# A change to a kernel

A Trainium2 kernel in Tile. Each change is traced through the code before it is run; then its result is given, and at the end why.

## The inputs

From the reference program:

~~~python
D_MODEL = 1024
BATCH = 1
SEQ = 1024
DEPTH = 4
DEC_BATCH = 8
DEC_SEQ = 4
PAST_LEN = 4096
PAGE_SIZE = 128
N_MIXERS = 3
N_LAYERS_A = (DEPTH + 2) // 3
N_LAYERS_B = (DEPTH + 1) // 3
N_LAYERS_C = DEPTH // 3
D_CONV = D_MODEL
CONV_A_WIDTH = 3
N_HEADS = 16
HEAD_DIM = D_MODEL // N_HEADS
N_KV = 2
HPG = N_HEADS // N_KV
D_ATT = N_HEADS * HEAD_DIM
CMP_BLOCK = 32
SLC_BLOCK = 64
CMP_PER_SLC = SLC_BLOCK // CMP_BLOCK
TOP_N = 16
N_LOCAL = 2
WINDOW = 512
Q_BLOCK = 32
NEG_INF = -1e30
FORCE = 1e9
D_RNN = D_MODEL
N_RG_BLOCKS = 4
RG_BLOCK = D_RNN // N_RG_BLOCKS
CONV_C_WIDTH = 4
RG_C = 8.0
ALPHA = (2 * DEPTH) ** 0.25
BETA = (8 * DEPTH) ** -0.25
LN_EPS = 1e-5
kernel_name = 'hybrid_conv_nsa_rglru_deepnorm_step'
~~~

The reference program's inputs, by name, type and shape:

~~~text
x_prompt: float32 [1, 1024, 1024]
x_sample: float32 [8, 4, 1024]
cache_nsa_kv: float32 [1, 320, 128, 4, 2, 64]
cache_nsa_win: float32 [1, 8, 512, 2, 2, 64]
state_conv_a: float32 [2, 8, 2, 1024]
state_lru_h: float32 [1, 8, 1024]
state_lru_conv: float32 [1, 8, 3, 1024]
page_table: int32 [8, 32]
ln_g: float32 [4, 1024]
ln_b: float32 [4, 1024]
a_w_in: float32 [2, 1024, 4096]
a_conv_w: float32 [2, 3, 1024]
a_w_out: float32 [2, 1024, 1024]
b_w_in: float32 [1, 1024, 2864]
b_w_cmp: float32 [1, 2, 32, 2, 64]
b_w_out: float32 [1, 1024, 1024]
c_w_in: float32 [1, 1024, 2048]
c_conv_w: float32 [1, 4, 1024]
c_conv_b: float32 [1, 1024]
c_w_a: float32 [1, 4, 256, 256]
c_b_a: float32 [1, 1024]
c_w_x: float32 [1, 4, 256, 256]
c_b_x: float32 [1, 1024]
c_lam: float32 [1, 1024]
c_w_out: float32 [1, 1024, 1024]
~~~

## The kernel

This version passes the check below. Parts that the changes do not touch are left out, as marked.

~~~python
from contextlib import ExitStack
import numpy as np
import concourse.bass as bass
import concourse.tile as tile
from concourse import mybir
F32 = mybir.dt.float32
F32R = mybir.dt.float32r
I32 = mybir.dt.int32
AF = mybir.ActivationFunctionType
ALU = mybir.AluOpType
AX = mybir.AxisListType
PSUM = bass.MemoryType.PSUM
DRAM = bass.MemoryType.DRAM
P = 128
D = 1024
NCH = 8
TP = 1024
TS = 32
T = TP + TS
TC = 352
NB, NT = 8, 4
PAST = 4096
ALPHA = 8 ** 0.25
EPS = 1e-5
BIG = 1e33
LNW = 2112
def shape_constants():
    f = np.float32
    p = np.arange(P)[:, None]
    out = {}
    a = np.arange(1024)[None] - 896
    posm = np.where(a <= p, a - p, -BIG).astype(f)
    w = np.arange(640)[None] - 512
    posw = np.where((w <= p) & (p - w < 512), w - p, -BIG).astype(f)
    c = 32 * (np.arange(60)[None] - 28) + 31
    posc = np.where(c <= p, c - p, -BIG).astype(f)
    out["posm"] = -np.concatenate([posc, posm, posw], 1)
    out["eb"] = (np.arange(60)[None] == 28 + p // 32).astype(f)
    out["m31"] = (p >= 31).astype(f)
    out["idxb"] = ((p % 4) * 8 + np.arange(8)[None]).astype(f)
    r = np.arange(P)
    s, g, t, h = r // 64, r // 32 % 2, r // 8 % 4, r % 8
    slope = (f(2.0) ** (f(-8.0) * (np.arange(1, 17).astype(f)) / f(16))).astype(f)
    srow = slope[g * 8 + h][:, None]
    n = np.arange(128)[None]
    tt = t[:, None]
    out["srow"] = srow
    out["cb"] = (srow * (PAST + tt - (32 * n + 31)).astype(f)).astype(f)
    out["di"] = (PAST + tt - 32 * n).astype(f)
    key = r[:, None] // 8 == r[None] // 8
    out["gs"] = key.astype(f)
    out["fold"] = (r[:, None] % 64 == np.arange(64)[None]).astype(f)
    ntm = np.zeros((P, 4, TS), f)
    for pr in range(4):
        kb, kt = np.arange(TS) // 4, np.arange(TS) % 4
        ok = (kb[None] == 2 * pr + s[:, None]) & (kt[None] <= tt)
        ntm[:, pr] = np.where(ok, srow * (tt - kt[None]), BIG)
    out["ntm"] = ntm.reshape(P, -1)
    u = 4 * np.arange(128)[None, None] + np.arange(4)[None, :, None]
    dist = 512 + tt[:, :, None] - u
    wb = np.where(dist < 512, srow[:, :, None] * dist, BIG).astype(f)
    out["wb"] = wb.reshape(P, 512)
    sel = np.zeros((P, 4, P), f)
    for pr in range(4):
        for row in range(P):
# ... lines 66 to 73 left out
CST, COLS = shape_constants()
SLOPES = (np.float32(2.0) ** (np.float32(-8.0) * (np.arange(1, 17).astype(np.float32)) / np.float32(16))).astype(np.float32)
R_G, R_B, R_CA, R_CC, R_CB, R_BA, R_BX, R_LAM, R_SA, R_SC, R_H = 0, 4, 8, 14, 18, 19, 20, 21, 22, 54, 78
NROWS = 86
class Trunk:
    def __init__(self, ctx, tc, io):
        self.ctx, self.tc, self.nc, self.io = ctx, tc, tc.nc, io
    def pool(self, name, bufs, stack=None, **kw):
        return (stack or self.ctx).enter_context(self.tc.tile_pool(name=name, bufs=bufs, **kw))
    def setup(self):
        nc = self.nc
        self.cp = self.pool("const", 1)
        self.wp = self.pool("w", 3)
        self.bp = self.pool("big", 17)
        self.dp = self.pool("scratch", 1, space=DRAM)
        self.pre = {}
        self.idf = self.cp.tile([P, P], F32, name="idf")
        from concourse.masks import make_identity
        make_identity(nc, self.idf)
        self.ones_m = self.cp.tile([P, P], F32, name="ones_m")
        nc.vector.memset(self.ones_m, 1.0 / D)
    def work(self, stack, nws, ncc):
        self.nwork = getattr(self, "nwork", 0) + 1
        self.ws = self.pool(f"ws{self.nwork}", nws, stack) if nws else None
        self.cc = self.pool(f"c{self.nwork}", ncc, stack)
    def small(self, stack):
        self.nsmall = getattr(self, "nsmall", 0) + 1
        return self.pool(f"l{self.nsmall}", 1, stack)
    def xt(self, dt=F32R, w=LNW):
        return self.bp.tile([P, w], dt, name="x", tag="big")
    def big(self, dt=F32, w=LNW):
        return self.bp.tile([P, w], dt, name="big", tag="big")
    def wsl(self, w=1088, dt=F32):
        return self.ws.tile([P, w], dt, name="ws", tag="ws")
    def ct(self, w=512, dt=F32):
        return self.cc.tile([P, w], dt, name="c", tag="c")
    def cst(self, name, dst):
        a, b = COLS[name]
        self.nc.sync.dma_start(dst, self.io["cst"][:, a:b])
    def params(self, pm):
        nc, io = self.nc, self.io
        self.PT = self.cp.tile([P, NCH, NROWS], F32, name="PT")
        st = self.wsl()
        for r, n, name in ((R_G, 4, "ln_g"), (R_B, 4, "ln_b"), (R_CA, 6, "a_conv_w"), (R_CC, 4, "c_conv_w"), (R_CB, 1, "c_conv_b"),
# ... lines 118 to 120 left out
            if len(a.shape) == 3:
                a = a.rearrange("a b c -> (a b) c")
            if len(a.shape) == 4:
                a = a.rearrange("a b d c -> (a b d) c")
            nc.sync.dma_start(st[r:r + n, 0:D], a)
        for h in range(2):
            ps = pm.tile([P, 4, P], F32, name="aux", tag="aux")
            for k in range(4):
                c = 4 * h + k
                nc.tensor.transpose(ps[:, k, 0:NROWS], st[0:NROWS, c * P:(c + 1) * P], self.idf[0:NROWS, 0:NROWS])
            nc.vector.tensor_copy(self.PT[:, 4 * h:4 * h + 4, :], ps[:, :, 0:NROWS])
    def par(self, c, r):
        return self.PT[:, c, r:r + 1]
    def split(self, hi, lo, src, eng_hi="act", eng_lo="dve"):
        nc = self.nc
        if eng_hi == "act":
            nc.scalar.copy(hi, src)
        else:
            nc.vector.tensor_copy(hi, src)
        e = nc.vector if eng_lo == "dve" else nc.gpsimd
        e.tensor_sub(lo, src, hi.bitcast(F32))
    def get_w(self, key, fn):
        if key not in self.pre:
            self.pre[key] = fn()
        return self.pre.pop(key)
    def fetch(self, items):
        for key, fn in items:
            self.pre[key] = fn()
    def load_w(self, src, lo="dve", small=False):
        nc = self.nc
        if small:
            w = self.wp.tile([P, LNW], F32R, name="w", tag="w")[:, 0:2048].rearrange("p (a k f) -> p a k f", a=2, k=8)
            for i in range(2):
                st = self.ct(512).rearrange("p (k f) -> p k f", k=4)
                nc.sync.dma_start(st, src[512 * i:512 * i + 512].rearrange("(k p) f -> p k f", p=P))
                self.split(w[:, 0, 4 * i:4 * i + 4], w[:, 1, 4 * i:4 * i + 4], st, "act", lo)
            return w
        st = self.wsl(1024).rearrange("p (k f) -> p k f", k=8)
        nc.sync.dma_start(st, src.rearrange("(k p) f -> p k f", p=P))
        w = self.wp.tile([P, LNW], F32R, name="w", tag="w")[:, 0:2048].rearrange("p (a k f) -> p a k f", a=2, k=8)
        self.split(w[:, 0], w[:, 1], st, "act", lo)
        return w
    def dense(self, ps, w, X, j):
        for _ in self.dense_steps(ps, w, X, slice(j * TC, (j + 1) * TC)):
            pass
    def dense_steps(self, ps, w, X, sl):
        n = 0
        for k in range(NCH):
            xh, xl = X[k][:, 0, sl], X[k][:, 1, sl]
            for a, b in ((w[:, 0, k], xh), (w[:, 0, k], xl), (w[:, 1, k], xh)):
                self.nc.tensor.matmul(ps, a, b, start=n == 0, stop=n == 23)
                n += 1
            if k % 2:
                yield
    def view2(self, t):
        return t[:, 0:2 * T].rearrange("p (a n) -> p a n", a=2)
    def mm(self, pm):
        return pm.tile([P, 512], F32, name="mm", tag="mm")
    def aux(self, pm, dt=F32):
        return pm.tile([P, 512], dt, name="aux", tag="aux")
    def load_x(self, pm):
        nc, io = self.nc, self.io
        X = [self.view2(self.xt()) for _ in range(NCH)]
        toks = [(i * P, P) for i in range(8)] + [(TP, TS)]
        tiles = []
        for i, (t0, n) in enumerate(toks):
# ... lines 187 to 193 left out
        for grp in (toks[0:3], toks[3:6], toks[6:9]):
# ... lines 195 to 201 left out
    def out_phase(self, pm, wsrc, U, X, ln, lp, res=None, spill=None, final=None, nxt=()):
# ... lines 203 to 207 left out
        stat = lp.tile([P, 3, 24], F32, name="stat")
        W = {}
        order = [(c, j) for c in range(5) for j in range(3)] + [(c, j) for j in range(3) for c in (5, 6, 7)]
        PIECES = ((0, 0), (P, 0), (224, 32))
        def norm(j):
# ... lines 213 to 229 left out
            RB = []
# ... lines 231 to 288 left out
    def put_rows(self, pm, SC, n, dests):
        nc = self.nc
        rows = self.wsl(D)
        for h in range(2):
            ps = self.aux(pm)
            for k in range(4):
                nc.tensor.transpose(ps[0:n, k * P:(k + 1) * P], SC[:, 4 * h + k, 0:n], self.idf)
            nc.vector.tensor_copy(rows[0:n, h * 512:(h + 1) * 512], ps[0:n, :])
        for a, b, dst in dests:
            nc.sync.dma_start(dst, rows[a:b, 0:D])
    def layer_a(self, pm, a, X, lp, side=None):
        nc, io = self.nc, self.io
        stt = nc.vector.scalar_tensor_tensor
        win = io["a_w_in"][a]
        U = [None] * NCH
        SC = lp.tile([P, NCH, 36], F32, name="SC")
# ... lines 305 to 356 left out
    def first_a(self, a):
        win = self.io["a_w_in"][a]
        return [(("a", a, w, 0), lambda w=w: self.load_w(win[:, w * D:w * D + P])) for w in (0, 2, 3)]
    def softplus(self, lp):
        nc = self.nc
        t = lp.tile([P, 12, NCH], F32, name="sp")
        lam = self.PT[:, :, R_LAM]
        x, n, r, e, f, c, m, acc = (t[:, i] for i in range(8))
# ... lines 365 to 400 left out
    def layer_c(self, pm, X, lp):
        nc, io = self.nc, self.io
        stt = nc.vector.scalar_tensor_tensor
        win = io["c_w_in"][0]
        SC = lp.tile([P, NCH, 36], F32, name="SC")
        sp, hb = self.softplus(lp)
        U = [None] * NCH
        def conv_in(n):
            ucs = []
            for c in (2 * n, 2 * n + 1):
                W = self.get_w(("c", c), lambda: self.load_w(win[:, c * P:(c + 1) * P]))
# ... lines 412 to 441 left out
        def gates(n, ucs):
# ... lines 443 to 445 left out
            wax = self.wp.tile([P, LNW], F32R, name="w", tag="w")[:, 0:2048].rearrange("p (a w k f) -> p a w k f", a=2, w=2, k=2)
# ... lines 447 to 491 left out
        def gate_out(n, h2):
            for i in range(2):
                c = 2 * n + i
                W = self.load_w(win[:, D + c * P:D + (c + 1) * P])
# ... lines 496 to 506 left out
        prev = None
# ... lines 508 to 517 left out
    def first_c(self):
        win = self.io["c_w_in"][0]
        return [(("c", c), lambda c=c: self.load_w(win[:, c * P:(c + 1) * P])) for c in (0, 1)]
# ... lines 521 to 524 left out
        state = {}
# ... lines 526 to 544 left out
    def cache_setup(self):
        nc, io = self.nc, self.io
        self.raw = self.dp.tile([NB, P, 32, 256], F32, name="raw")
        self.kcd = self.dp.tile([P, NB, 256], F32, name="kcd")
        pt = self.cp.tile([P, NB], I32, name="pt")
        src = io["page_table"].rearrange("b p -> p b")
        for q in range(4):
            nc.sync.dma_start(pt[q::4, :], src)
        ptf, ix = self.cp.tile([P, NB], F32, name="ptf"), self.cp.tile([P, NB], F32, name="ix")
        nc.vector.tensor_copy(ptf, pt)
        self.cst("idxb", ix)
        idf, idx = self.cp.tile([P, NB, 8], F32, name="idf8"), self.cp.tile([P, NB, 8], I32, name="idx8")
# ... lines 557 to 562 left out
    def compress_part(self, b0):
        nc, io = self.nc, self.io
        acc = self.wsl(1024).rearrange("p (b f) -> p b f", b=4)
        for jg in range(8):
# ... lines 567 to 570 left out
            for b in range(b0, b0 + 4):
                G = self.big()[:, 0:2048]
# ... lines 573 to 587 left out
    def kv_weights(self, half, k2):
        nc = self.nc
        c0, nw = D + 384 * half, 384 + 48 * half
        pool, tag = (self.wp, "w") if k2 < 3 else (self.bp, "big")
        w = pool.tile([P, LNW], F32R, name=tag, tag=tag)[:, 0:4 * nw].rearrange("p (a k f) -> p a k f", a=2, k=2)
        st = self.wsl(2 * nw).rearrange("p (k f) -> p k f", k=2)
        nc.sync.dma_start(st, self.io["b_w_in"][0][k2 * 256:(k2 + 1) * 256, c0:c0 + nw].rearrange("(k p) f -> p k f", p=P))
        self.split(w[:, 0], w[:, 1], st, "act", "dve")
        return w
    def first_b(self):
        win = self.io["b_w_in"][0]
        return [(("q", c), lambda c=c: self.load_w(win[:, c * P:(c + 1) * P])) for c in range(3)]
    def q_stack(self, q, ps, c, sl, n):
        nc = self.nc
        g = c // 4
        rh, rl = slice(64 * g, 64 * g + 64), slice(64 - 64 * g, 128 - 64 * g)
        for hl in range(2):
            sc = -0.125 / float(SLOPES[2 * c + hl])
            src = ps[64 * hl:64 * hl + 64, 0:n]
            nc.scalar.activation(q[rh, hl, sl], src, AF.Copy, scale=sc)
            nc.vector.scalar_tensor_tensor(out=q[rl, hl, sl], in0=src, scalar=sc, in1=q[rh, hl, sl].bitcast(F32), op0=ALU.mult, op1=ALU.subtract)
    def q_tile(self):
        return self.big(F32R)[:, 0:2048].rearrange("p (a n) -> p a n", a=2)
    def b_queries(self, pm, X, bs):
        nc = self.nc
        win = self.io["b_w_in"][0]
        QS = bs.tile([P, NCH, TS], F32, name="QS")
        q0 = self.q_tile()
        for c in range(NCH):
            W = self.get_w(("q", c), lambda: self.load_w(win[:, c * P:(c + 1) * P]))
# ... lines 618 to 628 left out
    def b_project(self, pm, X, bs, ds, side):
        nc, io = self.nc, self.io
        K = [self.big(F32R).rearrange("p (g n) -> p g n", g=2) for _ in range(2)]
        KL = self.big(F32R).rearrange("p (b n) -> p b n", b=2)
        V = [self.big(F32R)[:, 0:2048].rearrange("p (g t f) -> p g t f", g=2, t=8) for _ in range(2)]
        VC = bs.tile([32, 2, P], F32R, name="VC")
        KN = ds.tile([P, 2, 2, TS], F32R, name="KN")
        VN = ds.tile([32, 2, 2, P], F32R, name="VN")
        G = bs.tile([P, 8, 48], F32, name="G")
        GS = ds.tile([P, 48], F32, name="GSm")
# ... lines 639 to 641 left out
        eb = ds.tile([P, 60], F32, name="eb")
        self.cst("eb", eb)
        m31 = ds.tile([P, 1], F32, name="m31")
# ... lines 645 to 650 left out
        def put_k(br, ps, g0, n):
            off = 32 if br == 0 else 0
            for g in range(2):
                kd = K[br]
                r0, r1 = slice(64 * g, 64 * g + 64), slice(64 - 64 * g, 128 - 64 * g)
                sl = slice(g0, g0 + n)
                nc.scalar.copy(kd[r0, g, sl], ps[r0, 0:n])
                nc.scalar.copy(kd[r1, g, sl], ps[r0, 0:n])
                nc.vector.tensor_sub(KL[r0, br, sl], ps[r0, 0:n], kd[r0, g, sl].bitcast(F32))
        for half in range(2):
# ... lines 661 to 733 left out
    def scores(self, ps, QB, ks, pr, n):
        m = 0
        for s in range(2):
            kh, kl = ks[s]
            for a, k in ((0, kh), (0, kl), (1, kh)):
                self.nc.tensor.matmul(ps[:, 0:n], QB[:, a, 2 * pr + s], k, start=m == 0, stop=m == 5)
                m += 1
    def decode_gates(self, pm, B, bs):
        nc = self.nc
        ghm = bs.tile([P, 16], F32, name="ghm")
# ... lines 744 to 746 left out
        gm = bs.tile([32, 48], F32, name="gm")
        nc.vector.tensor_copy(gm, B["GS"][96:128])
        GR = bs.tile([P, 4, 3], F32, name="GR")
# ... lines 750 to 762 left out
    def decode_prepare(self, pm, QS, bs):
        nc, io = self.nc, self.io
        ts = nc.vector.tensor_scalar
        srow = bs.tile([P, 1], F32, name="srow")
# ... lines 767 to 769 left out
        QB = self.big(F32R)[:, 0:2048].rearrange("p (a b m) -> p a b m", a=2, b=NB)
# ... lines 771 to 786 left out
        PC, DM = pcd[:, 0], pcd[:, 1]
        st = bs.tile([P, 4, 24], F32, name="dst")
# ... lines 789 to 819 left out
    def decode_scores(self, pm, B, bs, pr, out):
        nc, io, Dc = self.nc, self.io, self.Dc
        QB, GR, KN = Dc["QB"], Dc["GR"], B["KN"]
        st = bs.tile([P, 32], F32, name="st", tag="st", bufs=2)
        SN = bs.tile([P, 96], F32, name="SN", tag="SN", bufs=2)
# ... lines 825 to 827 left out
        def keys(srcs):
            k = self.wp.tile([P, LNW], F32R, name="w", tag="w")[:, 0:2048].rearrange("p (s a n) -> p s a n", s=2, a=2)
            for s in range(2):
                tp = self.aux(pm)
                for i in range(4):
                    nc.tensor.transpose(tp[:, i * P:(i + 1) * P], srcs[s][i], self.idf)
                self.split(k[:, s, 0], k[:, s, 1], tp, "act", "dve")
            return [(k[:, s, 0], k[:, s, 1]) for s in range(2)]
        S = [self.xt(F32)[:, 0:2048].rearrange("p (g f) -> p g f", g=4) for _ in range(2)]
# ... lines 837 to 850 left out
        SW = self.ct(512)
# ... lines 852 to 887 left out
        out.update(S=S, SN=SN, SW=SW, wr=wr)
        yield
    def decode_values(self, pm, B, bs, pr, A, OS):
        nc, Dc = self.nc, self.Dc
        VN = B["VN"]
        S, SN, SW, wr = A["S"], A["SN"], A["SW"], A["wr"]
        fold = bs.tile([P, 64], F32, name="fold", tag="fold", bufs=1)
        self.cst("fold", fold)
        O = [pm.tile([P, 512], F32, name="oo", tag="oo")[:, 0:256] for _ in range(2)]
        cnt = [0, 0]
        total = 32 + 1 + 4 + 2
        def pv(ws, vs, n=P):
            k = len(ws)
            tp = self.aux(pm)
            for i, w in enumerate(ws):
                nc.tensor.transpose(tp[0:n, i * P:(i + 1) * P], w, self.idf)
            pt = self.wsl(1024, F32R)[:, 0:k * 256].rearrange("p (i s a r) -> p i s a r", i=k, s=2, a=2)
            src = tp[0:n, 0:k * P].rearrange("p (i s r) -> p i s r", i=k, s=2)
            nc.scalar.copy(pt[0:n, :, :, 0, :], src)
            nc.vector.tensor_sub(pt[0:n, :, :, 1, :], src, pt[0:n, :, :, 0, :].bitcast(F32))
            for i in range(k):
                for s in range(2):
                    nc.tensor.matmul(O[s], pt[0:n, i, s].rearrange("p a r -> p (a r)"), vs[s][i], start=cnt[s] == 0, stop=cnt[s] == total - 1)
                    cnt[s] += 1
        def vsplit(src):
            out = [[], []]
            for s in range(2):
                v = self.wsl(1024, F32R).rearrange("p (j a f) -> p j a f", j=4, a=2)
                self.split(v[:, :, 0], v[:, :, 1], src[:, s], "act" if s else "dve", "pool")
                out[s] = [v[:, i].rearrange("p a f -> p (a f)") for i in range(4)]
            return out
# ... lines 919 to 945 left out
        for g in range(2):
            for par in range(2):
                for s in range(2):
                    b = 2 * pr + s
                    src = ps[64 * g:64 * g + 64, s * 64 + 32 * g:s * 64 + 32 * g + 32].rearrange("p (t h) -> p t h", t=4)[:, :, par::2]
                    dst = OS[64 * par:64 * par + 64, 4 * g:4 * g + 4, 4 * b:4 * b + 4].rearrange("p c t -> p t c")
                    nc.vector.tensor_copy(dst, src)
        yield
    def decode(self, pm, B, bs, OS):
        prev = None
        for pr in range(5):
            A = {}
            sg = self.decode_scores(pm, B, bs, pr, A) if pr < 4 else iter(())
            vg = self.decode_values(pm, B, bs, pr - 1, prev, OS) if prev is not None else iter(())
            while True:
                a, b = next(sg, 0), next(vg, 0)
                if a == 0 and b == 0:
                    break
            prev = A
    def prompt_attention(self, ctx, B, X, q0, OS, ud, bs):
        nc = self.nc
        K, KL, V, VC, G = B["K"], B["KL"], B["V"], B["VC"], B["G"]
        win = self.io["b_w_in"][0]
        psS = self.pool("psS", 2, ctx, space=PSUM)
        psT = self.pool("psT", 2, ctx, space=PSUM)
        psO = self.pool("psO", 1, ctx, space=PSUM)
        psD = self.pool("psD", 1, ctx, space=PSUM)
        zd = self.dp.tile([NCH, P, T], F32, name="zd")
        pp = self.pool("att", 1, ctx)
        posm = self.big()[:, 0:1724]
        self.cst("posm", posm)
        C0, S0, W0 = 0, 60, 60 + 1024
        ring = [self.big(), self.wp.tile([P, LNW], F32, name="w", tag="w")]
        ring += [pp.tile([P, 1696], F32, name=f"pr{i}") for i in range(NRING - 2)]
        NR = len(ring)
        Q = {0: q0}
        def smax(h, i, S):
            g, hl = h // 8, h % 2
            kr = slice(64 * g, 64 * g + 64)
            q = Q[h // 2]
            n = (i + 1) * P
            W = min(n, 640)
            w0 = n - W
            qs, qh = q[:, hl, i * P:(i + 1) * P], q[kr, hl, i * P:(i + 1) * P]
            sl = float(SLOPES[h])
            def mm(o, br, a, b):
                nc.tensor.matmul(o, qs, K[br][:, g, a:b], start=True, stop=False)
                nc.tensor.matmul(o, qh, KL[kr, br, a:b], start=False, stop=True)
            A = psS.tile([P, 2, 512], F32, name="A")
            wide = n + 32 > 512
            if not wide:
                mm(A[:, 0, 0:n + 32], 0, 0, n + 32)
                csl, ssl, bsl = A[:, 0, 0:32], A[:, 0, 32:32 + n], posm[:, S0 + 1024 - n:S0 + 1024]
                out = S[:, 32:32 + n]
            else:
                w = n // 2
                c0 = 32 if w + 32 <= 512 else 0
                mm(A[:, 0, 0:c0 + w], 0, 32 - c0, 32 + w)
                mm(A[:, 1, 0:w], 0, 32 + w, 32 + n)
                f = A.rearrange("p a b -> p (a b)")
                ssl = f[:, c0:c0 + 2 * (512 - c0)].rearrange("p (a b) -> p a b", a=2)[:, :, 0:w]
                csl = A[:, 0, 0:32]
                bsl = posm[:, S0 + 1024 - n:S0 + 1024].rearrange("p (a b) -> p a b", a=2)
                out = S[:, 32:32 + n].rearrange("p (a b) -> p a b", a=2)
            yield
            Bq = psS.tile([P, 2, 512], F32, name="A")
            if W <= 512:
                mm(Bq[:, 0, 0:W], 1, w0, n)
                wsl, wbs, wout = Bq[:, 0, 0:W], posm[:, W0 + 640 - W:W0 + 640], S[:, 1056:1056 + W]
            else:
                mm(Bq[:, 0, 0:320], 1, w0, w0 + 320)
                mm(Bq[:, 1, 0:320], 1, w0 + 320, n)
                wsl, wbs, wout = Bq[:, :, 0:320], posm[:, W0:W0 + 640].rearrange("p (a b) -> p a b", a=2), S[:, 1056:1696].rearrange("p (a b) -> p a b", a=2)
            if wide and c0 == 0:
                mm(Bq[:, 0, 320:352], 0, 0, 32)
                csl = Bq[:, 0, 320:352]
            yield
            st = bs.tile([P, 9], F32, name="ast", tag="ast", bufs=4)
            def ttr(o, a, b, k):
                nc.vector.tensor_tensor_reduce(out=o, in0=a, in1=b, scale=sl, scalar=3e38, op0=ALU.add, op1=ALU.min, accum_out=st[:, k:k + 1])
            ttr(out, ssl, bsl, 1)
            ttr(S[:, 0:32], csl, posm[:, C0 + 28 - 4 * i:C0 + 60 - 4 * i], 0)
            ttr(wout, wsl, wbs, 2)
            yield
            parts = ((1, 32, n), (0, 0, 32), (2, 1056, W))
            for k, a, m in parts:
                nc.scalar.activation(S[:, a:a + m], S[:, a:a + m], AF.Exp, bias=st[:, k:k + 1], scale=-1.0, accum_out=st[:, 3 + k:4 + k])
            nc.vector.reciprocal(st[:, 6:9], st[:, 3:6])
            for k, a, m in parts:
                nc.gpsimd.tensor_scalar(S[:, a:a + m], S[:, a:a + m], G[:, i, 16 * k + h:16 * k + h + 1], st[:, 6 + k:7 + k], op0=ALU.mult, op1=ALU.mult)
            yield
        O2 = psO.tile([P, 2, 256], F32, name="O")
        def pv_groups(i0):
            full = [(0, 0)] + [(1, kb) for kb in range(i0 + 1)] + [(2, kb) for kb in range(max(0, i0 - 3), i0 + 1)]
            slots = []
            for ty, kb in full:
                slots += [(ty, kb, 0), (ty, kb, 1)]
            slots += [(1, i0 + 1, 1), (2, i0 + 1, 1)] + ([(2, i0 - 4, 0)] if i0 >= 4 else [])
            return slots, [slots[a:a + 4] for a in range(0, len(slots), 4)]
        def pv(unit, h, i0, Ss, OF):
            g, par = h // 8, h % 2
            O = O2[:, unit % 2]
            slots, groups = pv_groups(i0)
            total = 2 * len({(ty, kb) for ty, kb, _ in slots})
            done = [0]
            def mm(grp, H, L):
                i = 0
                while i < len(grp):
                    ty, kb, qi = grp[i]
                    two = i + 1 < len(grp) and grp[i + 1][:2] == (ty, kb)
                    w = 2 if two else 1
                    kk = 32 if ty == 0 else P
                    v = VC[:, g] if ty == 0 else V[ty - 1][:, g, kb]
                    o0 = 0 if two else qi
                    for M in (H, L):
                        nc.tensor.matmul(O[:, o0 * P:(o0 + w) * P], v[0:kk], M[0:kk, i * P:(i + w) * P], start=done[0] == 0, stop=done[0] == total - 1,
                                         skip_group_check=True)
                        done[0] += 1
                    i += w
            queue = []
            for grp in groups:
                n = len(grp) * P
                tp = psT.tile([P, 512], F32, name="T")
                for b, (ty, kb, qi) in enumerate(grp):
                    S = Ss[qi]
                    if ty == 0:
                        src = S[:, 0:P]
                    elif ty == 1:
                        src = S[:, 32 + kb * P:32 + (kb + 1) * P]
                    else:
                        o = 1056 + kb * P - max(0, (i0 + qi + 1) * P - 640)
                        src = S[:, o:o + P]
                    nc.tensor.transpose(tp[:, b * P:(b + 1) * P], src, self.idf)
                H, L = self.ct(512, F32R), self.ct(512, F32R)
                nc.scalar.copy(H[:, 0:n], tp[:, 0:n])
                nc.vector.tensor_sub(L[:, 0:n], tp[:, 0:n], H[:, 0:n].bitcast(F32))
                queue.append((grp, H, L))
                if len(queue) > PVLAG:
                    mm(*queue.pop(0))
                yield
            for x in queue:
                mm(*x)
            rs = slice(64 * par, 64 * par + 64)
            nc.scalar.copy(OF[rs, 256:512], O[64:128])
            nc.vector.tensor_add(OF[rs, 0:256], O[0:64], OF[rs, 256:512])
            yield
        def emit_u(c, t0, n, o, z):
            nc.gpsimd.tensor_mul(o, o, z)
            u = (self.ct(512, F32R) if n > TS else bs.tile([P, 64], F32R, name="us", tag="us", bufs=2)).rearrange("p (a n) -> p a n", a=2)
            self.split(u[:, 0], u[:, 1], o, "act", "pool")
            nc.sync.dma_start(ud[c][:, :, t0:t0 + n].bitcast(F32), u.bitcast(F32))
        jobs = [("z", 0)] + [x for c in range(1, NCH) for x in (("q", c), ("z", c))]
        Wn = {}
        def weight(k):
            if k < len(jobs) and k not in Wn:
                ty, c = jobs[k]
                Wn[k] = self.load_w(win[:, (1840 if ty == "z" else 0) + c * P:(1840 if ty == "z" else 0) + (c + 1) * P], "pool", small=True)
        def projections():
            for k, (ty, c) in enumerate(jobs):
                weight(k)
                weight(k + 1)
                if ty == "q":
                    Q[c] = self.q_tile()
                for j in range(3):
                    ps = psD.tile([P, 512], F32, name="D")[:, 0:TC]
                    sl = slice(j * TC, (j + 1) * TC)
                    for i, _ in enumerate(self.dense_steps(ps, Wn[k], X, sl)):
                        if i == 3:
                            if ty == "q":
                                self.q_stack(Q[c], ps, c, slice(j * TC, min((j + 1) * TC, TP)), TC if j < 2 else 320)
                            else:
                                th = self.ct(TC)
                                nc.scalar.activation(th, ps, AF.Tanh, scale=0.5)
                                nc.vector.scalar_tensor_tensor(out=th, in0=th, scalar=1.0, in1=ps, op0=ALU.add, op1=ALU.mult)
                                nc.sync.dma_start(zd[c][:, sl], th)
                                if j == 2:
                                    emit_u(c, TP, TS, OS[:, c], th[:, 320:352])
                        yield
                state["jobs"] = k + 1
        state = {"jobs": 0, "acc": 0.0}
        proj = projections()
        def fill(x):
            state["acc"] += x
            while state["acc"] >= 1:
                next(proj, None)
                state["acc"] -= 1
        def need(k):
            while state["jobs"] < k:
                next(proj)
        units = [(2 * c + hl, i0) for c in range(NCH) for i0 in (0, 2, 4, 6) for hl in range(2)]
        OFs = {}
        def run_pv(k):
            h, i0 = units[k]
            if h % 2 == 0:
                OFs[h // 2, i0] = self.ct(512)
            OF = OFs[h // 2, i0]
            yield from pv(k, h, i0, [ring[(2 * k + q) % NR][:, 0:1696] for q in range(2)], OF)
            if h % 2:
                c = h // 2
                need(2 * c + 1)
                z = self.ct(256)
                nc.sync.dma_start(z, zd[c][:, i0 * P:(i0 + 2) * P])
                emit_u(c, i0 * P, 256, OF[:, 0:256], z)
        prev, pvg = None, iter(())
        left = 0
        for t in range(2 * len(units) + NR + 1):
            k = (t - NR + 1) // 2
            if (t - NR + 1) % 2 == 0 and 0 <= k < len(units):
                pvg = run_pv(k)
                left = len(pv_groups(units[k][1])[1]) + 1
                half = left // 2
            if t < 2 * len(units):
                h, i0 = units[t // 2]
                need(2 * (h // 2))
                cur = smax(h, i0 + t % 2, ring[t % NR])
                next(cur)
            else:
                cur = None
            if prev is not None:
                next(prev)
            todo = half if left and (t - NR + 1) % 2 == 0 else left
            a = (todo + 1) // 2
            for _ in range(a):
                next(pvg, None)
                fill(FILL / 4)
            if cur is not None:
                next(cur)
            fill(FILL / 2)
            for _ in range(todo - a):
                next(pvg, None)
            left -= todo
            if left <= 0:
                for _ in pvg:
                    pass
            if cur is not None:
                next(cur)
            prev = cur
    def layer_b(self, X, stack, bs):
        nc = self.nc
        ud = self.dp.tile([NCH, P, 2, T], F32R, name="ud")
        OS = bs.tile([P, NCH, TS], F32, name="OS")
        side = self.compress_part(4)
        with ExitStack() as c1:
            ds = self.small(c1)
            with ExitStack() as c2:
                self.work(c2, 3, 8)
                pm = Banks(self.pool("pm_b", 1, c2, space=PSUM), {"mm": 5, "aux": 3})
                QS, q0 = self.b_queries(pm, X, ds)
                B = self.b_project(pm, X, bs, ds, side)
                for _ in side:
                    pass
                for _ in self.decode_prepare(pm, QS, ds):
                    pass
                self.decode_gates(pm, B, ds)
            with ExitStack() as c2:
                self.work(c2, 4, 5)
                pm = Banks(self.pool("pm_d", 1, c2, space=PSUM), {"mm": 2, "aux": 4, "oo": 2})
                self.decode(pm, B, ds, OS)
        X = [self.view2(self.xt()) for _ in range(NCH)]
        for c in range(NCH):
            nc.sync.dma_start(X[c].bitcast(F32), self.xs[c].bitcast(F32))
        with ExitStack() as c2:
            self.work(c2, 0, 8)
            self.prompt_attention(c2, B, X, q0, OS, ud, bs)
        self.work(stack, 3, 8)
        U = []
        for c in range(NCH):
            u = self.view2(self.big(F32R))
            nc.sync.dma_start(u.bitcast(F32), ud[c].bitcast(F32))
            U.append(u)
        return U
NRING, PVLAG, FILL = 4, 1, 1.7
class Banks:
    def __init__(self, pool, bufs):
        self.pool, self.bufs = pool, bufs
    def tile(self, shape, dtype, name, tag):
        return self.pool.tile(shape, dtype, name=name, tag=tag, bufs=self.bufs[tag])
def trunk(ctx, tc, io, layers="ABCA"):
    k = Trunk(ctx, tc, io)
    k.setup()
    def banks(stack, name):
        return Banks(k.pool(name, 1, stack, space=PSUM), {"mm": 5, "aux": 3})
    done = len(layers)
    fin = layers[-1]
    xd = k.dp.tile([NCH, P, T], F32, name="xd")
    k.xs = k.dp.tile([NCH, P, 2, T], F32R, name="xs")
    with ExitStack() as c1:
        lp = k.small(c1)
        k.work(c1, 5, 7)
        pm = banks(c1, "pm_0")
        X = k.load_x(pm)
# ... lines 1237 to 1241 left out
        if layers[0] == "A":
            U = k.layer_a(pm, 0, X, lp, side)
# ... lines 1244 to 1253 left out
    if "B" in layers:
        with ExitStack() as c1:
            lp = k.small(c1)
            U = k.layer_b(X, c1, lp)
            pm = banks(c1, "pm_1")
            X = [k.view2(k.xt()) for _ in range(NCH)]
# ... lines 1260 to 1263 left out
    if "C" in layers:
        with ExitStack() as c1:
# ... lines 1266 to 1268 left out
            U = k.layer_c(pm, X, lp)
# ... lines 1270 to 1273 left out
    with ExitStack() as c1:
# ... lines 1275 to 1277 left out
        U = k.layer_a(pm, 1, X, lp)
        k.out_phase(pm, io["a_w_out"][1], U, X, 3, lp, final=k.make_final(pm))
_INS = ["x_prompt", "x_sample", "cache_nsa_kv", "cache_nsa_win", "state_conv_a", "state_lru_h", "state_lru_conv", "page_table",
        "ln_g", "ln_b", "a_w_in", "a_conv_w", "a_w_out", "b_w_in", "b_w_cmp", "b_w_out",
        "c_w_in", "c_conv_w", "c_conv_b", "c_w_a", "c_b_a", "c_w_x", "c_b_x", "c_lam", "c_w_out"]
_OUTS = [("y_prompt", (1, 1024, 1024)), ("y_sample", (8, 4, 1024)), ("conv_a_prompt", (2, 1, 2, 1024)), ("conv_a_sample", (2, 8, 2, 1024)),
# ... lines 1284 to 1287 left out
def kernel(**inputs):
# ... lines 1289 to 1292 left out
    for name in _INS:
        a = np.ascontiguousarray(inputs[name])
        arrays[f"in_{name}"] = a
        io[name] = nc.dram_tensor(f"in_{name}", a.shape, mybir.dt.from_np(a.dtype), kind="ExternalInput").ap()
    arrays["in_cst"] = CST
    io["cst"] = nc.dram_tensor("in_cst", CST.shape, F32, kind="ExternalInput").ap()
    for name, shape in _OUTS:
        io["o_" + name] = nc.dram_tensor(f"out_{name}", shape, F32, kind="ExternalOutput").ap()
# ... lines 1301 to 1306 left out
~~~

## The check

Each version is built for the chip and then run in the instruction-level simulator with its race detector on. The run must end, and the outputs must be finite and agree with the reference within bounds. A version can fail by a data race, a semaphore race, a deadlock, NaN or inf, wrong values, a read of memory that it has not written, or a refusal by the build. The simulator fills memory that was never written with NaN and refuses most reads of bytes that still belong to an earlier tile. Tile gives a tile its slot at its first write; tiles of one tag take their slots in the order in which the code first writes them, while other ready work may be reordered; a deadlock over slots is found when the kernel is built.

## Change 1, to the kernel above

~~~diff
--- before.py
+++ after.py
@@ -34,7 +34,7 @@
     posw = np.where((w <= p) & (p - w < 512), w - p, -BIG).astype(f)
     c = 32 * (np.arange(60)[None] - 28) + 31
     posc = np.where(c <= p, c - p, -BIG).astype(f)
-    out["posm"] = -np.concatenate([posc, posm, posw], 1)
+    out["posm"] = -np.concatenate([posc, posw[:, 0:320], posm], 1)
     out["eb"] = (np.arange(60)[None] == 28 + p // 32).astype(f)
     out["m31"] = (p >= 31).astype(f)
     out["idxb"] = ((p % 4) * 8 + np.arange(8)[None]).astype(f)
@@ -146,14 +146,14 @@
     def fetch(self, items):
         for key, fn in items:
             self.pre[key] = fn()
-    def load_w(self, src, lo="dve", small=False):
+    def load_w(self, src, lo="dve", piece=None):
         nc = self.nc
-        if small:
+        if piece is not None:
             w = self.wp.tile([P, LNW], F32R, name="w", tag="w")[:, 0:2048].rearrange("p (a k f) -> p a k f", a=2, k=8)
-            for i in range(2):
-                st = self.ct(512).rearrange("p (k f) -> p k f", k=4)
-                nc.sync.dma_start(st, src[512 * i:512 * i + 512].rearrange("(k p) f -> p k f", p=P))
-                self.split(w[:, 0, 4 * i:4 * i + 4], w[:, 1, 4 * i:4 * i + 4], st, "act", lo)
+            for i in range(4):
+                st = piece(256).rearrange("p (k f) -> p k f", k=2)
+                nc.sync.dma_start(st, src[256 * i:256 * i + 256].rearrange("(k p) f -> p k f", p=P))
+                self.split(w[:, 0, 2 * i:2 * i + 2], w[:, 1, 2 * i:2 * i + 2], st, "act", lo)
             return w
         st = self.wsl(1024).rearrange("p (k f) -> p k f", k=8)
         nc.sync.dma_start(st, src.rearrange("(k p) f -> p k f", p=P))
@@ -972,10 +972,17 @@
         psD = self.pool("psD", 1, ctx, space=PSUM)
         zd = self.dp.tile([NCH, P, T], F32, name="zd")
         pp = self.pool("att", 1, ctx)
-        posm = self.big()[:, 0:1724]
+        C0, W0, S0 = 0, 60, 60 + 320
+        NPOS = S0 + 1024
+        slot = [self.big(), self.big(), self.wp.tile([P, LNW], F32, name="w", tag="w")]
+        posm = slot[0][:, 0:NPOS]
         self.cst("posm", posm)
-        C0, S0, W0 = 0, 60, 60 + 1024
-        ring = [self.big(), self.wp.tile([P, LNW], F32, name="w", tag="w")]
+        ring = [t[:, 0:1696] for t in slot[1:]]
+        rest = [slot[0][:, NPOS + i * TC:NPOS + (i + 1) * TC] for i in range(2)] + [t[:, 1696:1696 + TC] for t in slot[1:]]
+        state = {"rest": 0, "jobs": 0, "acc": 0.0}
+        def piece(n=TC):
+            state["rest"] += 1
+            return rest[state["rest"] % len(rest)][:, 0:n]
         ring += [pp.tile([P, 1696], F32, name=f"pr{i}") for i in range(NRING - 2)]
         NR = len(ring)
         Q = {0: q0}
@@ -993,9 +1000,10 @@
                 nc.tensor.matmul(o, qh, KL[kr, br, a:b], start=False, stop=True)
             A = psS.tile([P, 2, 512], F32, name="A")
             wide = n + 32 > 512
+            pos = posm[:, S0 + 1024 - n:S0 + 1024]
             if not wide:
                 mm(A[:, 0, 0:n + 32], 0, 0, n + 32)
-                csl, ssl, bsl = A[:, 0, 0:32], A[:, 0, 32:32 + n], posm[:, S0 + 1024 - n:S0 + 1024]
+                csl, ssl, bsl = A[:, 0, 0:32], A[:, 0, 32:32 + n], pos
                 out = S[:, 32:32 + n]
             else:
                 w = n // 2
@@ -1005,101 +1013,110 @@
                 f = A.rearrange("p a b -> p (a b)")
                 ssl = f[:, c0:c0 + 2 * (512 - c0)].rearrange("p (a b) -> p a b", a=2)[:, :, 0:w]
                 csl = A[:, 0, 0:32]
-                bsl = posm[:, S0 + 1024 - n:S0 + 1024].rearrange("p (a b) -> p a b", a=2)
+                bsl = pos.rearrange("p (a b) -> p a b", a=2)
                 out = S[:, 32:32 + n].rearrange("p (a b) -> p a b", a=2)
-            yield
-            Bq = psS.tile([P, 2, 512], F32, name="A")
-            if W <= 512:
-                mm(Bq[:, 0, 0:W], 1, w0, n)
-                wsl, wbs, wout = Bq[:, 0, 0:W], posm[:, W0 + 640 - W:W0 + 640], S[:, 1056:1056 + W]
-            else:
-                mm(Bq[:, 0, 0:320], 1, w0, w0 + 320)
-                mm(Bq[:, 1, 0:320], 1, w0 + 320, n)
-                wsl, wbs, wout = Bq[:, :, 0:320], posm[:, W0:W0 + 640].rearrange("p (a b) -> p a b", a=2), S[:, 1056:1696].rearrange("p (a b) -> p a b", a=2)
-            if wide and c0 == 0:
-                mm(Bq[:, 0, 320:352], 0, 0, 32)
-                csl = Bq[:, 0, 320:352]
             yield
             st = bs.tile([P, 9], F32, name="ast", tag="ast", bufs=4)
             def ttr(o, a, b, k):
                 nc.vector.tensor_tensor_reduce(out=o, in0=a, in1=b, scale=sl, scalar=3e38, op0=ALU.add, op1=ALU.min, accum_out=st[:, k:k + 1])
             ttr(out, ssl, bsl, 1)
-            ttr(S[:, 0:32], csl, posm[:, C0 + 28 - 4 * i:C0 + 60 - 4 * i], 0)
+            if not (wide and c0 == 0):
+                ttr(S[:, 0:32], csl, posm[:, C0 + 28 - 4 * i:C0 + 60 - 4 * i], 0)
+            yield
+            Bq = psS.tile([P, 2, 512], F32, name="A")
+            if W <= 512:
+                mm(Bq[:, 0, 0:W], 1, w0, n)
+                wsl, wbs, wout = Bq[:, 0, 0:W], pos, S[:, 1056:1056 + W]
+            else:
+                mm(Bq[:, 0, 0:320], 1, w0, w0 + 320)
+                mm(Bq[:, 1, 0:320], 1, w0 + 320, n)
+                wsl, wout = Bq[:, :, 0:320], S[:, 1056:1696].rearrange("p (a b) -> p a b", a=2)
+                wbs = slot[0][:, W0:W0 + 2048].rearrange("p (a b) -> p a b", a=2)[:, :, 0:320]
+            if wide and c0 == 0:
+                mm(Bq[:, 0, 320:352], 0, 0, 32)
+                csl = Bq[:, 0, 320:352]
+            yield
+            if wide and c0 == 0:
+                ttr(S[:, 0:32], csl, posm[:, C0 + 28 - 4 * i:C0 + 60 - 4 * i], 0)
             ttr(wout, wsl, wbs, 2)
             yield
-            parts = ((1, 32, n), (0, 0, 32), (2, 1056, W))
-            for k, a, m in parts:
+            def fin(k, a, m):
                 nc.scalar.activation(S[:, a:a + m], S[:, a:a + m], AF.Exp, bias=st[:, k:k + 1], scale=-1.0, accum_out=st[:, 3 + k:4 + k])
+            fin(1, 32, n)
+            yield
+            fin(0, 0, 32)
+            fin(2, 1056, W)
+            yield
             nc.vector.reciprocal(st[:, 6:9], st[:, 3:6])
-            for k, a, m in parts:
+            for k, a, m in ((0, 0, 32), (1, 32, n), (2, 1056, W)):
                 nc.gpsimd.tensor_scalar(S[:, a:a + m], S[:, a:a + m], G[:, i, 16 * k + h:16 * k + h + 1], st[:, 6 + k:7 + k], op0=ALU.mult, op1=ALU.mult)
             yield
         O2 = psO.tile([P, 2, 256], F32, name="O")
-        def pv_groups(i0):
-            full = [(0, 0)] + [(1, kb) for kb in range(i0 + 1)] + [(2, kb) for kb in range(max(0, i0 - 3), i0 + 1)]
-            slots = []
-            for ty, kb in full:
-                slots += [(ty, kb, 0), (ty, kb, 1)]
-            slots += [(1, i0 + 1, 1), (2, i0 + 1, 1)] + ([(2, i0 - 4, 0)] if i0 >= 4 else [])
-            return slots, [slots[a:a + 4] for a in range(0, len(slots), 4)]
-        def pv(unit, h, i0, Ss, OF):
-            g, par = h // 8, h % 2
+        def pv_groups(i):
+            blocks = [(0, 0)] + [(1, kb) for kb in range(i + 1)] + [(2, kb) for kb in range(max(0, i - 4), i + 1)]
+            slots = [(ty, kb, hl) for ty, kb in blocks for hl in range(2)]
+            return [slots[a:a + 4] for a in range(0, len(slots), 4)]
+        queue = []
+        def pop():
+            if queue:
+                queue.pop(0)()
+        def pv(unit):
+            c, i = units[unit]
+            g = c // 4
+            Ss = [ring[(2 * unit + q) % NR] for q in range(2)]
             O = O2[:, unit % 2]
-            slots, groups = pv_groups(i0)
-            total = 2 * len({(ty, kb) for ty, kb, _ in slots})
+            groups = pv_groups(i)
+            total = sum(len(x) for x in groups)
             done = [0]
             def mm(grp, H, L):
-                i = 0
-                while i < len(grp):
-                    ty, kb, qi = grp[i]
-                    two = i + 1 < len(grp) and grp[i + 1][:2] == (ty, kb)
-                    w = 2 if two else 1
+                for x in range(0, len(grp), 2):
+                    ty, kb, _ = grp[x]
                     kk = 32 if ty == 0 else P
                     v = VC[:, g] if ty == 0 else V[ty - 1][:, g, kb]
-                    o0 = 0 if two else qi
                     for M in (H, L):
-                        nc.tensor.matmul(O[:, o0 * P:(o0 + w) * P], v[0:kk], M[0:kk, i * P:(i + w) * P], start=done[0] == 0, stop=done[0] == total - 1,
-                                         skip_group_check=True)
+                        nc.tensor.matmul(O, v[0:kk], M[0:kk, x * P:(x + 2) * P], start=done[0] == 0, stop=done[0] == total - 1)
                         done[0] += 1
-                    i += w
-            queue = []
+                if grp is groups[-1]:
+                    OF = self.ct(512, F32R)
+                    o, t = OF[:, 0:P].bitcast(F32), OF[0:64, 256:512].bitcast(F32)
+                    nc.scalar.copy(t, O[64:128])
+                    for hl in range(2):
+                        nc.vector.tensor_add(o[64 * hl:64 * hl + 64], O[0:64, hl * P:(hl + 1) * P], t[:, hl * P:(hl + 1) * P])
+                    need(2 * c + 1)
+                    z = piece(P)
+                    nc.sync.dma_start(z, zd[c][:, i * P:(i + 1) * P])
+                    emit_u(c, i * P, P, o, z, OF[:, P:256], OF[:, 0:P])
             for grp in groups:
                 n = len(grp) * P
                 tp = psT.tile([P, 512], F32, name="T")
-                for b, (ty, kb, qi) in enumerate(grp):
-                    S = Ss[qi]
+                for b, (ty, kb, hl) in enumerate(grp):
+                    S = Ss[hl]
                     if ty == 0:
                         src = S[:, 0:P]
                     elif ty == 1:
                         src = S[:, 32 + kb * P:32 + (kb + 1) * P]
                     else:
-                        o = 1056 + kb * P - max(0, (i0 + qi + 1) * P - 640)
-                        src = S[:, o:o + P]
+                        x = 1056 + kb * P - max(0, (i + 1) * P - 640)
+                        src = S[:, x:x + P]
                     nc.tensor.transpose(tp[:, b * P:(b + 1) * P], src, self.idf)
                 H, L = self.ct(512, F32R), self.ct(512, F32R)
                 nc.scalar.copy(H[:, 0:n], tp[:, 0:n])
                 nc.vector.tensor_sub(L[:, 0:n], tp[:, 0:n], H[:, 0:n].bitcast(F32))
-                queue.append((grp, H, L))
+                queue.append(lambda grp=grp, H=H, L=L: mm(grp, H, L))
                 if len(queue) > PVLAG:
-                    mm(*queue.pop(0))
+                    pop()
                 yield
-            for x in queue:
-                mm(*x)
-            rs = slice(64 * par, 64 * par + 64)
-            nc.scalar.copy(OF[rs, 256:512], O[64:128])
-            nc.vector.tensor_add(OF[rs, 0:256], O[0:64], OF[rs, 256:512])
-            yield
-        def emit_u(c, t0, n, o, z):
+        def emit_u(c, t0, n, o, z, hi, lo):
             nc.gpsimd.tensor_mul(o, o, z)
-            u = (self.ct(512, F32R) if n > TS else bs.tile([P, 64], F32R, name="us", tag="us", bufs=2)).rearrange("p (a n) -> p a n", a=2)
-            self.split(u[:, 0], u[:, 1], o, "act", "pool")
-            nc.sync.dma_start(ud[c][:, :, t0:t0 + n].bitcast(F32), u.bitcast(F32))
+            self.split(hi, lo, o, "act", "pool")
+            for a, t in ((0, hi), (1, lo)):
+                nc.sync.dma_start(ud[c][:, a, t0:t0 + n].bitcast(F32), t.bitcast(F32))
         jobs = [("z", 0)] + [x for c in range(1, NCH) for x in (("q", c), ("z", c))]
         Wn = {}
         def weight(k):
             if k < len(jobs) and k not in Wn:
                 ty, c = jobs[k]
-                Wn[k] = self.load_w(win[:, (1840 if ty == "z" else 0) + c * P:(1840 if ty == "z" else 0) + (c + 1) * P], "pool", small=True)
+                Wn[k] = self.load_w(win[:, (1840 if ty == "z" else 0) + c * P:(1840 if ty == "z" else 0) + (c + 1) * P], "pool", piece)
         def projections():
             for k, (ty, c) in enumerate(jobs):
                 weight(k)
@@ -1114,72 +1131,54 @@
                             if ty == "q":
                                 self.q_stack(Q[c], ps, c, slice(j * TC, min((j + 1) * TC, TP)), TC if j < 2 else 320)
                             else:
-                                th = self.ct(TC)
+                                th = piece()
                                 nc.scalar.activation(th, ps, AF.Tanh, scale=0.5)
                                 nc.vector.scalar_tensor_tensor(out=th, in0=th, scalar=1.0, in1=ps, op0=ALU.add, op1=ALU.mult)
                                 nc.sync.dma_start(zd[c][:, sl], th)
                                 if j == 2:
-                                    emit_u(c, TP, TS, OS[:, c], th[:, 320:352])
+                                    us = bs.tile([P, 2, TS], F32R, name="us", tag="us", bufs=2)
+                                    emit_u(c, TP, TS, OS[:, c], th[:, 320:352], us[:, 0], us[:, 1])
                         yield
                 state["jobs"] = k + 1
-        state = {"jobs": 0, "acc": 0.0}
         proj = projections()
-        def fill(x):
-            state["acc"] += x
-            while state["acc"] >= 1:
-                next(proj, None)
-                state["acc"] -= 1
         def need(k):
             while state["jobs"] < k:
                 next(proj)
-        units = [(2 * c + hl, i0) for c in range(NCH) for i0 in (0, 2, 4, 6) for hl in range(2)]
-        OFs = {}
-        def run_pv(k):
-            h, i0 = units[k]
-            if h % 2 == 0:
-                OFs[h // 2, i0] = self.ct(512)
-            OF = OFs[h // 2, i0]
-            yield from pv(k, h, i0, [ring[(2 * k + q) % NR][:, 0:1696] for q in range(2)], OF)
-            if h % 2:
-                c = h // 2
-                need(2 * c + 1)
-                z = self.ct(256)
-                nc.sync.dma_start(z, zd[c][:, i0 * P:(i0 + 2) * P])
-                emit_u(c, i0 * P, 256, OF[:, 0:256], z)
-        prev, pvg = None, iter(())
-        left = 0
-        for t in range(2 * len(units) + NR + 1):
-            k = (t - NR + 1) // 2
-            if (t - NR + 1) % 2 == 0 and 0 <= k < len(units):
-                pvg = run_pv(k)
-                left = len(pv_groups(units[k][1])[1]) + 1
-                half = left // 2
-            if t < 2 * len(units):
-                h, i0 = units[t // 2]
-                need(2 * (h // 2))
-                cur = smax(h, i0 + t % 2, ring[t % NR])
-                next(cur)
+        units = [(c, i) for c in range(NCH) for i in ORD]
+        prev, pvg, left = None, iter(()), 0
+        nt = 2 * len(units)
+        for t in range(nt + NR + 1):
+            ev = []
+            k, r = divmod(t - NR + 1, 2)
+            if r == 0 and 0 <= k < len(units):
+                pvg = pv(k)
+                left = len(pv_groups(units[k][1]))
+                todo = left // 2
+            else:
+                todo = left
+            left -= todo
+            ev += [((x + PV0) / todo, pvg) for x in range(todo)]
+            if t < nt:
+                c, i = units[t // 2]
+                need(2 * c)
+                cur = smax(2 * c + t % 2, i, ring[t % NR])
+                ev += [(x, cur) for x in TCUR]
             else:
                 cur = None
             if prev is not None:
-                next(prev)
-            todo = half if left and (t - NR + 1) % 2 == 0 else left
-            a = (todo + 1) // 2
-            for _ in range(a):
-                next(pvg, None)
-                fill(FILL / 4)
-            if cur is not None:
-                next(cur)
-            fill(FILL / 2)
-            for _ in range(todo - a):
-                next(pvg, None)
-            left -= todo
-            if left <= 0:
-                for _ in pvg:
-                    pass
-            if cur is not None:
-                next(cur)
+                ev += [(x, prev) for x in TPREV]
+            state["acc"] += FILLS[units[min(t, nt - 1) // 2][1]]
+            nf = int(state["acc"])
+            state["acc"] -= nf
+            ev += [((x + .5) / nf, proj) for x in range(nf)]
+            ev.sort(key=lambda e: e[0])
+            for _, g in ev:
+                next(g, None)
             prev = cur
+        while queue:
+            pop()
+        for _ in proj:
+            pass
     def layer_b(self, X, stack, bs):
         nc = self.nc
         ud = self.dp.tile([NCH, P, 2, T], F32R, name="ud")
@@ -1214,7 +1213,9 @@
             nc.sync.dma_start(u.bitcast(F32), ud[c].bitcast(F32))
             U.append(u)
         return U
-NRING, PVLAG, FILL = 4, 1, 1.7
+NRING, PVLAG, PV0 = 4, 2, 0.5
+FILLS, ORD = (1.5,) * 8, (0, 4, 2, 6, 1, 5, 3, 7)
+TCUR, TPREV = (0.0, 0.15, 0.35, 0.7), (0.1, 0.4, 0.45)
 class Banks:
     def __init__(self, pool, bufs):
         self.pool, self.bufs = pool, bufs
~~~

### Trace

1. The hunks in order.
- `posm` constant: now posc (60), posw's first 320 columns, then posm (1024).
- `load_w`: four 256-column stagings from `piece` replace two `ct(512)`.
- `prompt_attention` setup: `slot` (two `big`, one `w`), `posm` in `slot[0]`, `ring` cut to 1696 columns, and `rest`, four 352-column leftovers.
- `smax`: seven yields, writes to S moved earlier, window bias taken from the shared table.
- `pv`: a unit is one chunk pair (c, i) with both heads; `queue` survives across units, PVLAG 2.
- `emit_u`: takes hi and lo; two DMAs.
- Main loop: events sorted by fractional times; `NRING, PVLAG, PV0 = 4, 2, 0.5`, `TCUR`, `TPREV`, `ORD`.

2. Do the widths fit? 60+320+1024 = 1404 = `NPOS`. `rest` in `slot[0]` ends at 1404+704 = 2108, and in the others at 1696+352 = 2048; a tile has 2112 columns. How COLS is formed is left out. The slot count is unchanged: two `big` and one `w`, as earlier.

3. Is the shared window bias the same data? For W ≤ 512, W = n and `pos` covers distances p-w up to 127+384 = 511, so the `< 512` mask never acts. For W = 640 the view starts at 60, steps 1024, and takes 320: columns 60..379 hold posw's first half; columns 1084..1403 hold posm offsets -192..127, distance at most 319. Both equal the old table.

4. `rest` rotates over four pieces. Each user (`st`, `th`, `z`) is written and consumed within adjacent program lines, and the tiles live throughout, so rotation becomes tracked dependencies rather than a slot release. That use is sound.

5. `need` does a bare `next(proj)`; can it hit the end of the generator? Job k+1 counts as done at call 12(k+1)+1. Unit 0's last group is popped at t=5, time 0.5. Fill calls by then are 7 through t=4 plus one at 0.25, so 8; `need(1)` raises this to 13, an offset of 5. For general c the point is t=16c+5, with 24c+8 fills plus 5 = 24c+13, exactly the requirement. For c=7 the count is 181, and the 181st call came through `next(g, None)`. `need(15)` therefore makes no call. The margin is zero, yet it holds.

6. Q tiles: Q[2]'s first write comes at proj call 40, about t=23; Q[0]'s last matmul is emitted at t=15. The 17-slot use therefore does not block. For tag "c" (8 slots), the live tiles are at most six H/L and one OF; by the time L of the next group needs a slot, its old owner was read by the popped matmul.

7. `OF` layout: o in columns 0..127, hi in 128..255, t in 256..511 on partitions 0..63. `lo` overwrites o after hi was read from it, in place at the same elements. `nc.scalar.copy(t, O[64:128])` reads PSUM on ScalarE, and the add has one PSUM input on VectorE, which the Trainium skill's PSUM page allows. GpSimd touches only SBUF.

8. `O2` is one bank with two halves. A `start` matmul clears the bank's written bits but not its data, as the PSUM page says. All matmuls of unit k are popped before unit k+1's first one, so no open sum loses its bits.

9. Now the ring. `smax` at step t writes `ring[t % NR]`, and unit k reads `ring[(2 * unit + q) % NR]`, with NR=4. From `divmod(t - NR + 1, 2)`, unit k runs at t=2k+3 (first half of its groups) and at t=2k+4 (the rest). At t=2k+4 the current smax writes ring[(2k+4)%4] = ring[2k%4], which is unit k's head-0 tile. Only the event times within that step keep the readers ahead of the writers.

10. The old loop placed the first write (the third `next(cur)`) after all the step's pv calls. In the new order `TCUR = (0.0, 0.15, 0.35, 0.7)` gives: A matmuls at 0.0, `ttr(out, ssl, bsl, 1)` at 0.15, Bq matmuls at 0.35, and `ttr(wout, wsl, wbs, 2)` at 0.7. The pv events are at `(x + PV0) / todo`.

11. Unit 0 (i=0) has 3 blocks, 6 slots, groups of 4 and 2. At t=4 the one remaining group is at 0.5 and reads columns 1056..1183 of ring[0]. The 0.15 write touches only columns 0..415 (unit 2, i=2, n=384); the window write comes at 0.7. Unit 0 survives.

12. Unit 1 (c=0, i=4) has 1+5+5 = 11 blocks, 22 slots, 6 groups. Groups 1 to 3 are cmp and selected blocks, run at t=5. Groups 4 to 6 are window blocks, run at t=6 with todo=3, at 0.167, 0.5 and 0.833. Does group 6 beat the window write? It does not: 0.833 is after 0.7. Group 6 is block kb=4; `x = 1056 + kb * P - max(0, (i + 1) * P - 640)` gives 1568, so it transposes S[:, 1568:1696] of ring[2] for head 0.

13. At t=6 the current smax is units[3] = (0, 6) on ring[6%4] = ring[2], with n=896 and W=640. Its `wout` is S[:, 1056:1696], covering that block. In program order the overwrite precedes the transpose, so Tile gives the transpose a dependency on the new write, with no race and no deadlock. It then reads unnormalised scores of another query block. The finding is certain on every schedule, because dependencies follow program order.

14. What do those bytes hold? Columns 1568..1695 are the diagonal block of i=6; the bias table holds +BIG = 1e33 where the key is later than the query. The op `scale=sl`, add, gives about 1e33 times the slope, before `fin` turns them into zeros by Exp. These finite giants pass through the transpose, the H/L copies and V, giving O near 1e33 for tokens 512..639.

15. From there `emit_u` multiplies by z and stores u; the output projection carries such values to a layer norm. The lines of `norm` are left out; any variance in fp32 squares about 1e33 and leaves the range of fp32. Inf or NaN should follow, though an inverse of inf could turn to zero and hide it as wrong values.

16. Other late readers are similar: unit i=7 has 7 groups, 4 of them in its second step, the last at 0.875. Its successor by two is i=4, whose window write at 0.7 also covers all 640 columns.

17. Weighing: the setup, bias table, proj counts and PSUM use hold. The window overwrite at 0.7 ahead of the read at 0.833 is certain, first met at t=6. The forecast is non-finite data from masked 1e33 entries reaching the normalisation; finite wrong values are the second possibility.

Verdict before the run: it produces NaN or inf (chance of passing: 4 in 100).

### Result

The version produced NaN or inf.

~~~text
NonfiniteError: dt.float32@big_17366_set+352:[[2112, 128], [1, 352]]_acted has 24448 nonfinite elements, 54.26136363636363%
~~~

## Trying a fix

Steps 12 and 13 found this. The 24448 elements are 128 rows of 191 columns: likely tokens 512..638 of i=4 and 640..703 of i=5. The write at 0.15 also precedes selected-block reads, at 0.25 for i=1 and 0.167 for i=5. Even steps need every write after the reads.

~~~diff
--- before.py
+++ after.py
@@ -1163,5 +1163,5 @@
                 need(2 * c)
                 cur = smax(2 * c + t % 2, i, ring[t % NR])
-                ev += [(x, cur) for x in TCUR]
+                ev += [(x, cur) for x in TCUR[t % 2]]
             else:
                 cur = None
@@ -1216,5 +1216,6 @@
 NRING, PVLAG, PV0 = 4, 2, 0.5
 FILLS, ORD = (1.5,) * 8, (0, 4, 2, 6, 1, 5, 3, 7)
-TCUR, TPREV = (0.0, 0.15, 0.35, 0.7), (0.1, 0.4, 0.45)
+TCUR = ((0.0, 0.9, 0.92, 0.95), (0.0, 0.15, 0.35, 0.7))
+TPREV = (0.1, 0.4, 0.45)
 class Banks:
     def __init__(self, pool, bufs):
~~~

At even t the largest `todo` is 4, so the last transposes come at 0.875, before the first score write at 0.9. At odd t the ring tile belongs to a unit already finished, so the early times stay. The four advances per step and the `proj` and `pv` times are unchanged, which keeps the zero margin of `need`. The later `A` release costs no extra PSUM slot. What remains is a value error elsewhere that the non-finite data hid. Chance of passing: 88 in 100.

The patched version passed the check.

The run confirms the patched order; it was not run on a chip. The patch cures the fault, but no run moved the window or the selected write alone. It gives up early writes and the early `Bq` matmuls at even t. "Even steps need every write after the reads" is too strong: second halves of i=0, 2 and 3 lose nothing. The tokens named rest on left-out lines of `out_phase`.

## Why change 1 failed

The rule is in the printed `ring` indexing: at t=2k+4 `smax` reuses the head-0 tile of unit k, whose second-half transposes are still to come, so each write there must follow the reads of the same columns. Tile's dependencies follow the order written. The wrong order is in the program itself, so a chip would compute with the overwritten scores too (not run). The original kernel made the first score write only after the step's pv calls.

The trace in hindsight. Steps 12 and 13 decided it.

Step 14 is false in its range: "O near 1e33 for tokens 512..639". Token 639 is row 127, whose diagonal has no masked key, so the range is 512..638.

Step 16 names only i=7. Recounted, i=5 and i=6 also lose their diagonal block, and i=1 reads finite wrong scores in its last two groups, under i=3. The patched version has none of these: at even t the reads end by 0.875 and the writes start at 0.9.

Step 15 rested on the left-out `norm`; the result settles that non-finite data appeared.

To carry over. When a software pipeline is rescheduled by fractional event times over a shared ring, compare, for each pair of units that share a slot, the last read of each range of columns with the first write to those columns by the unit that reuses the slot. A write to other columns may come earlier. Tile keeps conflicting accesses in the order the code emits them, so a write emitted early is not reported as a race.
